# A change to a kernel

A Trainium2 kernel in raw Bass. Each change is traced through the code before it is run; then its result is given, and at the end why.

## The inputs

From the reference program:

~~~python
D_MODEL = 1024
BATCH = 1
SEQ = 256
DEPTH = 1
CHUNK = 64
CONV_WIDTH = 1024
CONV_K = 3
SSM_WIDTH = 512
SSM_GROUP = 16
SSM_GROUPS = SSM_WIDTH // SSM_GROUP
SSM_STATE = 64
DT_MIN = 1e-3
DT_MAX = 1e-1
N_BRANCHES = 2
IN_COLS = 3 * CONV_WIDTH + SSM_WIDTH + N_BRANCHES * D_MODEL
N_EXPERT_GROUPS = 4
EXPERTS_PER_GROUP = 8
N_EXPERTS = N_EXPERT_GROUPS * EXPERTS_PER_GROUP
EXPERT_FF = 512
TOP_K_INNER = 2
EPS = 1e-6
kernel_name = "hybrid_conv_s5_hiermoe_block"
_drawn_inputs = setup_inputs
def setup_inputs(seed: int = 0) -> dict:
    key = jax.random.key(seed)
    ks = jax.random.split(key, 24)
    f32 = jnp.float32
    nrm = lambda k, shape, scale: jax.random.normal(k, shape, f32) * scale
    L_, D = DEPTH, D_MODEL
    G, N, H = SSM_GROUPS, SSM_STATE, SSM_GROUP
    return {
        "x": nrm(ks[0], (BATCH, SEQ, D), 1.0),
        "norm_mix": 1.0 + nrm(ks[1], (L_, D), 0.01),
        "w_in": nrm(ks[2], (L_, D, IN_COLS), D ** -0.5),
        "conv_w": nrm(ks[3], (L_, CONV_K, 1, CONV_WIDTH), CONV_K ** -0.5),
        "conv_b": nrm(ks[4], (L_, CONV_WIDTH), 0.01),
        "w_conv_out": nrm(ks[5], (L_, CONV_WIDTH, D), CONV_WIDTH ** -0.5),
        "ssm_a_re": -0.5 + nrm(ks[6], (L_, G, N), 0.01),
        "ssm_a_im": jnp.pi * jnp.arange(N, dtype=f32)[None, None, :] + nrm(ks[7], (L_, G, N), 0.01),
        "ssm_log_dt": jax.random.uniform(ks[8], (L_, G), f32, math.log(DT_MIN), math.log(DT_MAX)),
        "ssm_b_re": nrm(ks[9], (L_, G, N, H), (2 * H) ** -0.5),
        "ssm_b_im": nrm(ks[10], (L_, G, N, H), (2 * H) ** -0.5),
        "ssm_c_re": nrm(ks[11], (L_, G, H, N), (2 * N) ** -0.5),
        "ssm_c_im": nrm(ks[12], (L_, G, H, N), (2 * N) ** -0.5),
        "ssm_d": nrm(ks[13], (L_, SSM_WIDTH), 1.0),
        "w_glu_a": nrm(ks[14], (L_, SSM_WIDTH, D), SSM_WIDTH ** -0.5),
        "w_glu_b": nrm(ks[15], (L_, SSM_WIDTH, D), SSM_WIDTH ** -0.5),
        "gate_bias": nrm(ks[16], (L_, N_BRANCHES, D), 0.01),
        "w_o": nrm(ks[17], (L_, D, D), D ** -0.5),
        "norm_ffn": 1.0 + nrm(ks[18], (L_, D), 0.01),
        "w_route_group": nrm(ks[19], (L_, D, N_EXPERT_GROUPS), D ** -0.5),
        "b_route_group": nrm(ks[20], (L_, N_EXPERT_GROUPS), 0.01),
        "w_route_expert": nrm(ks[21], (L_, D, N_EXPERTS), D ** -0.5),
        "b_route_expert": nrm(ks[22], (L_, N_EXPERTS), 0.01),
        "w_gate": nrm(jax.random.fold_in(ks[23], 0), (L_, N_EXPERTS, D, EXPERT_FF), D ** -0.5),
        "w_up": nrm(jax.random.fold_in(ks[23], 1), (L_, N_EXPERTS, D, EXPERT_FF), D ** -0.5),
        "w_down": nrm(jax.random.fold_in(ks[23], 2), (L_, N_EXPERTS, EXPERT_FF, D), EXPERT_FF ** -0.5),
        "norm_final": 1.0 + nrm(jax.random.fold_in(ks[23], 3), (D,), 0.01),
    }
def setup_inputs(seed=0):
    import zlib
    import numpy as np
    out = dict(_drawn_inputs(seed))
    spreads = {}
    factors = {'conv_b': 3.541,
     'ssm_a_re': 64.0,
     'ssm_log_dt': 16.452,
     'ssm_b_re': 25.32,
     'ssm_b_im': 17.075,
     'ssm_c_im': 12.059,
     'gate_bias': 8.0,
     'norm_ffn': 2.712,
     'b_route_group': 3.612,
     'b_route_expert': 8.0,
     'norm_final': 34.49,
     'ssm_a_im': 4.196,
     'ssm_c_re': 8.0}
    for name, (base, spread) in spreads.items():
        noise = np.random.default_rng([zlib.crc32(name.encode()), seed]).standard_normal(out[name].shape)
        drawn = base * np.exp(spread * noise) if base else spread * noise
        out[name] = __import__('jax').numpy.asarray(drawn.astype(out[name].dtype))
    for name, factor in factors.items():
        out[name] = (out[name] * factor).astype(out[name].dtype)
    return out
~~~

## The kernel

This version passes the check below. Parts that the changes do not touch are left out, as marked.

~~~python
from contextlib import ExitStack
import concourse.bass as bass
from concourse import mybir
D = 1024
T = 256
P = 128
KD = D // P
TB = T // P
SSM = 512
YB = SSM // P
GROUPS, STATE, GH = 32, 64, 16
ST = GROUPS * STATE // P
NEG, EG, NE = 4, 8, 32
FF = 512
KF = FF // P
EPS = 1e-6
UNIT = 4096
RING = 8
MIX_UNITS = 17
SLOTS = 32
PACK = P // SLOTS
PACKS = NE // PACK
PACK_UNITS = 12
BODY_PACKS = 2
BODY_UNITS = BODY_PACKS * PACK_UNITS
BODIES = PACKS // BODY_PACKS
ROUNDS = T // SLOTS
UNSELECTED = 1.0e4
TWO_PI = 6.283185307179586
PI_HI, PI_MID = 6.28125, 0.0019350051879882812
PI_LO = TWO_PI - PI_HI - PI_MID
ROUNDER = 12582912.0
PI_CLAMP = 3.1415925
EULER = 2.718281828459045
MASKED = -1.0e30
R_GMIX, R_CONVW, R_CONVB, R_GATEB, R_SSMD, R_ARE, R_AIM, N_ROWS = 0, 8, 32, 40, 56, 60, 76, 92
EVEN_BANKS, ODD_BANKS = (0, 1, 4, 5), (2, 3, 6, 7)
N_MAIN = 48
S5_LAG = 2
def mixer_schedule():
    order, step = [], 0
    for g in range(N_MAIN):
        order.append(("main", g))
        if g >= 4 and g % 2 == 0 and step < ST + S5_LAG:
            order.append(("s5", step))
            step += 1
    while step < ST + S5_LAG:
        order.append(("s5", step))
        step += 1
    return order
def block_kernel(nc, x_in, norm_mix, w_in, conv_w, conv_b, w_conv_out, a_re, a_im, log_dt, b_re, b_im,
# ... lines 52 to 56 left out
    ALU = mybir.AluOpType
    ACT = mybir.ActivationFunctionType
    AX = mybir.AxisListType
    SCHEDULE = mixer_schedule()
    ctx = ExitStack()
    with ctx:
        def sb(name, shape, dt=f32):
            return ctx.enter_context(nc.sbuf_tensor(name, shape, dt))
        def sem(name):
            return ctx.enter_context(nc.semaphore(name))
# ... lines 67 to 70 left out
        ident = sb("ident", [P, P])
        ones = sb("ones", [P, P])
        s5c = sb("s5c", [P, 16, ST])
        dt_t = sb("dt_t", [P, ST])
        eul = sb("eul", [P, ST])
        par_i = sb("par_i", [P, 1], i32)
        par = sb("par", [P, 2])
        ptmp = sb("ptmp", [P, 2, ST, 8])
        stat = sb("stat", [P, 12])
        halfneg = sb("halfneg", [P, 2])
        wr = sb("wr", [P, KD, NEG + NE])
        br = sb("br", [P, NEG + NE])
        rs = sb("rs", [P, 16, TB])
        iota = sb("iota", [P, NE])
        slot_no = sb("slot_no", [P, SLOTS])
        member = sb("member", [P, TB, NE], bf16)
        upper16 = sb("upper16", [P, P], bf16)
        ones16 = sb("ones16", [P, P], bf16)
        cnt_f = sb("cnt_f", [P, 1])
        most = sb("most", [P, 1], i32)
        def region(name, n):
            flat = sb(name, [P, n])
            def view(at, *shape):
                size = 1
                for d in shape:
                    size *= d
                assert at + size <= n
                names = "abcd"[:len(shape)]
                form = f"p ({' '.join(names)}) -> p {' '.join(names)}"
                return flat[:, at:at + size].rearrange(form, **dict(zip(names, shape)))
            return view
        x_region = region("x_region", UNIT)
        hT = x_region(TB * D, KD, T)
        x_sb = x_region(0, TB, D)
# ... lines 105 to 130 left out
        g_fin = y_region(0, D)
        conv_region = region("conv_region", 8 * T + 8)
        xs = conv_region(0, 2, T)
        v_sb = conv_region(2 * T, 2, T + 2)
        ct = conv_region(4 * T + 4, 2, T)
        gate = conv_region(6 * T + 4, 2, T)
        rt = conv_region(0, TB, 12, NE)
        sel = conv_region(768, TB, PACK, SLOTS)
        wsel = conv_region(1024, TB, PACK, SLOTS)
        wselT = conv_region(1280, TB, P)
        weight = conv_region(1536, TB, NE)
        rank = conv_region(1600, TB, NE)
        s5_region = region("s5_region", UNIT)
        BT = s5_region(0, YB, 2, P)
        CT = s5_region(1024, 2, YB, P)
# ... lines 146 to 152 left out
        bank = [ctx.enter_context(nc.psum_tensor(f"bank{i}", [P, 512], f32)) for i in range(8)]
# ... lines 154 to 176 left out
        hT_act = sem("hT_act")
        hT_dve = sem("hT_dve")
# ... lines 179 to 212 left out
        wo_psum = sem("wo_psum")
        x2_ready = sem("x2_ready")
        xg_dve = sem("xg_dve")
        xg_pool = sem("xg_pool")
        h2_ready = sem("h2_ready")
        h2T_psum = sem("h2T_psum")
        logits_psum = sem("logits_psum")
        expin_ready = sem("expin_ready")
        exp_ready = sem("exp_ready")
        member_ready = sem("member_ready")
        rank_psum = sem("rank_psum")
        most_ready = sem("most_ready")
        sel_ready = sem("sel_ready")
        wsel_ready = sem("wsel_ready")
# ... lines 227 to 245 left out
        EXTRAS = 3
        order = [(MIX_UNITS + i) % RING for i in range(BODY_UNITS)]
        SLOT_OF = [RING, RING + 1] + order[:RING] + [RING + 2] + order[RING:BODY_UNITS - EXTRAS]
        slots = [(ring[:, i, :], loaded[i]) for i in range(RING)]
        slots += list(zip((extra0, extra1, extra2), extra_in))
        MIX_FILLS = [len(range(i, MIX_UNITS, RING)) for i in range(RING)] + [0] * EXTRAS
        def last_in_slot(v):
            earlier = [w for w in range(v) if SLOT_OF[w] == SLOT_OF[v]]
            later = [w for w in range(BODY_UNITS) if SLOT_OF[w] == SLOT_OF[v]]
            return earlier[-1] if earlier else later[-1] - BODY_UNITS
        def mix_slot(u):
            return ring[:, u % RING, :]
        def mix_loaded(eng, u):
            eng.wait_ge(loaded[u % RING], 16 * (u // RING + 1))
        def w8(u):
            return mix_slot(u).rearrange("p (k n) -> p k n", k=KD)
        def w4(u):
            return mix_slot(u).rearrange("p (k n) -> p k n", k=4)
        U_U, U_XBC, U_CO, U_GA, U_GB, U_GLUB, U_GLUA, U_WO = 0, 1, 7, 9, 11, 13, 14, 15
        def psum_half(i):
            return bank[i // 2][:, (i % 2) * T:(i % 2) * T + T]
        def scaled_half(b, h):
            half = slice(512 * h, 512 * h + 512)
            return (h2[:, b, :, 64 * h:64 * h + 64].rearrange("p k q -> p q k"),
                    x_sb[:, b, half].rearrange("p (q k) -> p q k", k=KD),
                    g_ffn[:, half].rearrange("p (q k) -> p q k", k=KD))
        block = ctx.enter_context(nc.Block())
        @block.sync
        def _(sp):
            def in_cols(c0):
                return w_in[0].rearrange("(k p) n -> p k n", p=P)[:, :, c0:c0 + 512]
# ... lines 277 to 284 left out
            for r, n, src in ((R_GMIX, KD, norm_mix[0]), (R_CONVW, 3 * KD, conv_w[0].rearrange("a b c -> (a b c)")),
                              (R_CONVB, KD, conv_b[0]), (R_GATEB, 2 * KD, gate_bias[0].rearrange("a c -> (a c)")),
                              (R_SSMD, YB, ssm_d[0]), (R_ARE, ST, a_re[0].rearrange("g n -> (g n)")),
                              (R_AIM, ST, a_im[0].rearrange("g n -> (g n)"))):
                sp.dma_start(rows[r:r + n, :], src.rearrange("(r c) -> r c", c=P)).then_inc(rows_in, 16)
            sp.dma_start(logdt_row[:], log_dt[0:1, :]).then_inc(rows_in, 16)
            for u, src in enumerate(sources):
                if u == 1:
                    for i, part in enumerate((b_re, b_im)):
                        sp.dma_start(bld[:, i], part[0].rearrange("(t g) n h -> (g n) t h", g=2)).then_inc(b_in, 16)
                    for i, part in enumerate((c_re, c_im)):
                        sp.dma_start(cld[:, i], part[0].rearrange("(b g) h n -> (g h) b n", g=8)).then_inc(c_in, 16)
                if u == 5:
                    sp.dma_start(wr[:, :, 0:NEG], w_rg[0].rearrange("(p k) n -> p k n", p=P)).then_inc(route_in, 16)
                    sp.dma_start(wr[:, :, NEG:], w_re[0].rearrange("(p k) n -> p k n", p=P)).then_inc(route_in, 16)
                    sp.dma_start(br[:, 0:NEG], b_rg.to_broadcast([P, NEG])).then_inc(route_in, 16)
                    sp.dma_start(br[:, NEG:], b_re_.to_broadcast([P, NE])).then_inc(route_in, 16)
                if u >= RING:
                    sp.wait_ge(units_used, u - RING + 1)
                sp.dma_start(mix_slot(u).rearrange("p (k n) -> p k n", k=src.shape[1]), src).then_inc(loaded[u % RING], 16)
            gate_v = w_gate[0].rearrange("e (p k) n -> p e (k n)", p=P)
            up_v = w_up[0].rearrange("e (p k) n -> p e (k n)", p=P)
            down_v = w_down[0].rearrange("e (p c) n -> p e (c n)", p=P)
            def load_round(bodies_before):
                with sp.Fori(0, BODIES) as it:
                    for v in range(BODY_UNITS):
                        pk, w = v // PACK_UNITS, v % PACK_UNITS
                        dst, landed = slots[SLOT_OF[v]]
                        first = it * (BODY_PACKS * PACK) + pk * PACK
                        last = last_in_slot(v)
                        if SLOT_OF[v] == RING + 2:
                            sp.wait_ge(logits_psum, 1)
                            sp.wait_ge(h2_ready, TB)
                        elif last < 0 and SLOT_OF[v] < RING:
                            sp.wait_ge(units_used, MIX_UNITS - RING + v - 1)
                        sp.wait_ge(expert_units, (bodies_before + it + 1) * BODY_UNITS + (last + 1))
                        if w < 8:
                            view = gate_v if w % 2 == 0 else up_v
                            src = view[:, bass.ds(first, PACK), (w // 2) * 1024:(w // 2 + 1) * 1024]
                        else:
                            src = down_v[:, bass.ds(first, PACK), (w - 8) * D:(w - 7) * D]
                        sp.dma_start(dst.rearrange("p (e n) -> p e n", e=PACK), src).then_inc(landed, 16)
            sp.wait_ge(s_ready, ST)
            sp.wait_ge(q_used, ST)
            load_round(0)
            sp.wait_ge(most_ready, 1)
            most_r = sp.value_load(most[0:1, 0:1], min_val=0, max_val=T)
            with sp.Fori(1, ROUNDS) as rnd:
                with sp.If(most_r > rnd * SLOTS):
                    load_round(rnd * BODIES)
            for b, done in ((1, out_dve), (0, out_act)):
                sp.wait_ge(done, 1)
                sp.dma_start(out[0, b * P:(b + 1) * P, :], x_sb[:, b, :]).then_inc(stored, 16)
            sp.wait_ge(stored, 16 * TB)
        @block.gpsimd
        def _(pool):
            steps = [0]
            def link(ins):
                steps[0] += 1
                ins.then_inc(pool_step, 1)
                pool.wait_ge(pool_step, steps[0])
            nc.gpsimd.memset(halfneg[:], -0.5)
            nc.gpsimd.memset(eul[:], EULER)
            nc.gpsimd.memset(ones[:], 1.0)
            nc.gpsimd.memset(ones16[:], 1.0)
            nc.gpsimd.memset(zb, 0.0)
            nc.gpsimd.memset(v_sb, 0.0)
            nc.gpsimd.memset(lowT[:, 1], 0.0)
            nc.gpsimd.memset(highT[:, 1], 0.0)
            nc.gpsimd.memset(lowT[:, 0], 1.0)
            nc.gpsimd.memset(highT[:, 0], 1.0)
            link(nc.gpsimd.memset(ident[:], 0.0))
            nc.gpsimd.affine_select(out=ident[:], in_=ident[:], compare_op=ALU.not_equal, fill=1.0, base=0,
# ... lines 358 to 362 left out
            nc.gpsimd.iota(slot_no[:], pattern=[[1, SLOTS]], base=0, channel_multiplier=0,
                           allow_small_or_imprecise_dtypes=True).then_inc(slots_moved, 1)
            nc.gpsimd.iota(par_i[:], pattern=[[0, 1]], base=0, channel_multiplier=1).then_inc(consts, 1)
            pool.wait_ge(meansq, 1)
            nc.gpsimd.tensor_tensor(stat[:, 4:6], stat[:, 2:4], halfneg[:], ALU.pow).then_inc(rstd, 1)
            pool.wait_ge(cols_ready, 2)
            nc.gpsimd.tensor_tensor(dt_t[:], eul[:], s5c[:, 0, :], ALU.pow).then_inc(dt_ready, 1)
            pool.wait_ge(expo_ready, 1)
            nc.gpsimd.tensor_tensor(s5c[:, 2, :], eul[:], s5c[:, 1, :], ALU.pow).then_inc(rho_ready, 1)
            pool.wait_ge(powers_ready, 1)
            def rotations(b):
                if b >= 2:
                    pool.wait_ge(rot_used, b - 1)
                lo = [lowT[:, i, 4 * b:4 * b + 4, :].unsqueeze(2).to_broadcast([P, 4, 16, 16]) for i in range(2)]
                hi = [highT[:, i, 4 * b:4 * b + 4, :].unsqueeze(3).to_broadcast([P, 4, 16, 16]) for i in range(2)]
                o = [rot[:, b % 2, i].rearrange("p t (h l) -> p t h l", l=16) for i in range(2)]
                tmp = rtmp.rearrange("p t (h l) -> p t h l", l=16)
                nc.gpsimd.tensor_tensor(o[0], lo[0], hi[0], ALU.mult)
                link(nc.gpsimd.tensor_tensor(tmp, lo[1], hi[1], ALU.mult))
                link(nc.gpsimd.tensor_tensor(o[0], o[0], tmp, ALU.subtract))
                nc.gpsimd.tensor_tensor(o[1], lo[0], hi[1], ALU.mult)
                link(nc.gpsimd.tensor_tensor(tmp, lo[1], hi[0], ALU.mult))
                nc.gpsimd.tensor_tensor(o[1], o[1], tmp, ALU.add).then_inc(rot_ready, 1)
                pool.wait_ge(rot_ready, b + 1)
            def state_sums(t):
                s, sp = s_sb[:, t % 4], sprod[:, t % 2]
                pool.wait_ge(q_ready, t + 1)
                nc.gpsimd.tensor_tensor(s[:, 0, :], s[:, 0, :], sp[:, 1, :], ALU.subtract)
                nc.gpsimd.tensor_tensor(s[:, 1, :], s[:, 1, :], sp[:, 0, :], ALU.add).then_inc(s_ready, 1)
            rotations(0)
            rotations(1)
            for t in range(ST):
                state_sums(t)
                if t % 4 == 3 and t // 4 + 2 < YB:
                    rotations(t // 4 + 2)
            pool.wait_ge(ffn_in, 16)
            for b in range(TB):
                pool.wait_ge(x2_ready, 2 * b + 1)
                nc.gpsimd.tensor_tensor(*scaled_half(b, 0), ALU.mult).then_inc(xg_pool, 1)
            for n in range(2):
                pool.wait_ge(meansq, 2 + n)
                nc.gpsimd.tensor_tensor(stat[:, 4:6], stat[:, 2:4], halfneg[:], ALU.pow).then_inc(rstd, 1)
        @block.scalar
        def _(act):
            steps = [0]
            def link(ins):
                steps[0] += 1
                ins.then_inc(act_step, 1)
                act.wait_ge(act_step, steps[0])
            for b in range(TB):
                act.dma_start(x_sb[:, b, :], x_in[0, b * P:(b + 1) * P, :]).then_inc(x_in_s[b], 16)
            for b in range(TB):
                act.wait_ge(x_in_s[b], 16)
                if b:
                    act.wait_ge(sumsq, b)
                nc.scalar.activation(hT[:, 0:4, :].rearrange("p k t -> p (k t)"), x_sb[:, b, :], ACT.Square, accum_out=stat[:, b:b + 1]).then_inc(sumsq, 1)
            act.wait_ge(cols_psum, 1)
            nc.scalar.activation(cols[:, 0:N_ROWS], bank[0][:, 0:N_ROWS], ACT.Copy).then_inc(cols_ready, 1)
# ... lines 421 to 425 left out
            for k in EVEN_BANKS:
                act.wait_ge(hT_psum, k - k % 2 + 2)
                nc.scalar.activation(hT[:, k, :], psum_half(8 + k), ACT.Copy,
                                     scale=cols[:, R_GMIX + k:R_GMIX + k + 1]).then_inc(hT_act, 1)
            act.wait_ge(angle_ready, 1)
            nc.scalar.activation(s5c[:, 5, :], s5c[:, 4, :], ACT.Sin)
# ... lines 432 to 463 left out
            def s5(t):
                if t >= 6 and (t - 6) % 4 == 0:
                    gelu((t - 6) // 4)
                if t == ST + S5_LAG - 1:
                    gelu(YB - 1)
            def gelu(b):
                act.wait_ge(ypre_ready, b + 1)
                nc.scalar.activation(yT[:, b, :], yT[:, b, :], ACT.Gelu_apprx_tanh).then_inc(y_ready, 1)
# ... lines 472 to 475 left out
            for b in range(TB):
                act.dma_start(x_sb[:, b, :], x_in[0, b * P:(b + 1) * P, :]).then_inc(x_in_s[b], 16)
            act.dma_start(g_ffn, norm_ffn.to_broadcast([P, D])).then_inc(ffn_in, 16)
            act.wait_ge(ga_used, KD)
            for n in range(KD):
# ... lines 481 to 484 left out
            act.wait_ge(glu_psum, 2 * KD)
            act.dma_start(g_fin, norm_final.unsqueeze(0).to_broadcast([P, D])).then_inc(fin_in, 16)
            for b in range(TB):
                act.wait_ge(x2_ready, 2 * (b + 1))
                act.wait_ge(sumsq, 2 + b)
                nc.scalar.activation(y_sb, x_sb[:, b, :], ACT.Square, accum_out=stat[:, b:b + 1]).then_inc(sumsq, 1)
            for k in EVEN_BANKS:
                act.wait_ge(h2T_psum, k - k % 2 + 2)
                nc.scalar.activation(hT[:, k, :], psum_half(8 + k), ACT.Copy).then_inc(hT_act, 1)
            act.wait_ge(h2T_psum, KD)
            act.wait_ge(rstd, 2)
            for b in range(TB):
                nc.scalar.activation(h2[:, b], h2[:, b], ACT.Copy, scale=stat[:, 4 + b:5 + b]).then_inc(h2_ready, 1)
            for n in range(2):
# ... lines 499 to 501 left out
                else:
                    ins = nc.scalar.activation(rs[:, 9, :], rs[:, 8, :], ACT.Exp)
                ins.then_inc(exp_ready, 1)
            def experts(rnd):
                with act.Fori(0, BODIES) as it:
                    for pk in range(BODY_PACKS):
                        done = rnd * PACKS + it * BODY_PACKS + (pk + 1)
                        act.wait_ge(gather_psum, done * 2 - 1)
                        nc.scalar.activation(xT[:, 0:4, :], bank[6][:].rearrange("p (k s) -> p k s", k=4),
                                             ACT.Copy).then_inc(xT_act, 1)
                        act.wait_ge(wselT_psum, done)
                        nc.scalar.activation(wselT, bank[5][:, 0:TB * P].rearrange("p (b t) -> p b t", b=TB),
                                             ACT.Copy).then_inc(wselT_ready, 1)
                        act.wait_ge(up_psum, done)
                        nc.scalar.activation(silu, bank[4][:], ACT.Silu).then_inc(silu_ready, 1)
                        act.wait_ge(actT_psum, done)
                        nc.scalar.activation(actT, bank[4][:].rearrange("p (c s) -> p c s", c=KF),
                                             ACT.Copy).then_inc(actT_ready, 1)
                        act.wait_ge(down_psum, done)
                        nc.scalar.activation(y_sb[:, 0:512], bank[6][:], ACT.Copy).then_inc(y_act, 1)
            experts(0)
            act.wait_ge(most_ready, 1)
            most_r = act.value_load(most[0:1, 0:1], min_val=0, max_val=T)
            with act.Fori(1, ROUNDS) as rnd:
                with act.If(most_r > rnd * SLOTS):
                    experts(rnd)
            act.wait_ge(moe_psum, 1)
            for b in range(TB):
                for h in range(2):
                    i = 2 * b + h
                    if b == 1:
                        act.wait_ge(fg_ready, h + 1)
# ... lines 534 to 536 left out
            act.wait_ge(fg_ready, 4)
            nc.scalar.activation(x_sb[:, 0, :], x_sb[:, 0, :], ACT.Copy, scale=stat[:, 4:5]).then_inc(out_act, 1)
        @block.vector
        def _(dve):
            steps = [0]
            def link(ins):
                steps[0] += 1
                ins.then_inc(dve_step, 1)
                dve.wait_ge(dve_step, steps[0])
            V = nc.vector
            def mean_square():
                V.tensor_scalar(stat[:, 2:4], stat[:, 0:2], 1.0 / D, EPS, ALU.mult, ALU.add).then_inc(meansq, 1)
# ... lines 549 to 551 left out
            for b in range(TB):
                V.tensor_scalar(xn[:, b, :], x_sb[:, b, :], stat[:, 4 + b:5 + b], None, ALU.mult).then_inc(xn_ready, 1)
            dve.wait_ge(cols_ready, 2)
            dve.wait_ge(dt_ready, 1)
            are, aim = cols[:, R_ARE:R_ARE + ST], cols[:, R_AIM:R_AIM + ST]
            def c(i):
                return s5c[:, i, :]
# ... lines 559 to 562 left out
            for part in (PI_HI, PI_MID, PI_LO):
                link(V.scalar_tensor_tensor(c(3), c(7), -part, c(3), ALU.mult, ALU.add))
            V.tensor_scalar(c(4), c(3), PI_CLAMP, -PI_CLAMP, ALU.min, ALU.max).then_inc(angle_ready, 1)
            for k in ODD_BANKS:
                dve.wait_ge(hT_psum, k - k % 2 + 2)
                V.tensor_scalar(hT[:, k, :], psum_half(8 + k), cols[:, R_GMIX + k:R_GMIX + k + 1], None, ALU.mult)\
                    .then_inc(hT_dve, 1)
            dve.wait_ge(consts, 2)
            link(V.tensor_scalar(par_i[:], par_i[:], 4, 1, ALU.logical_shift_right, ALU.bitwise_and))
# ... lines 572 to 609 left out
            def power(i, k, tbl):
                return tbl[:, i, :, k:k + 1]
# ... lines 612 to 646 left out
            def conv(j):
                s = j % 2
                w = [cols[:, R_CONVW + KD * i + j:R_CONVW + KD * i + j + 1] for i in range(3)]
                dve.wait_ge(xs_ready, j + 1)
                dve.wait_ge(xbc_psum, 3 * j + 3)
                link(V.tensor_tensor(v_sb[:, s, 2:T + 2], bank[2 * s + 1][:, T:2 * T], xs[:, s, :], ALU.mult))
                link(V.tensor_scalar(ct[:, 0, :], v_sb[:, s, 2:T + 2], w[2], cols[:, R_CONVB + j:R_CONVB + j + 1],
                                     ALU.mult, ALU.add))
                link(V.scalar_tensor_tensor(ct[:, 1, :], v_sb[:, s, 1:T + 1], w[1], ct[:, 0, :], ALU.mult, ALU.add))
                link(V.scalar_tensor_tensor(ct[:, 0, :], v_sb[:, s, 0:T], w[0], ct[:, 1, :], ALU.mult, ALU.add))
                V.tensor_tensor(z_sb[:, j, :], bank[2 * s + 1][:, 0:T], ct[:, 0, :], ALU.mult).then_inc(z_ready, 1)
                dve.wait_ge(z_ready, j + 1)
# ... lines 659 to 686 left out
            def y_pre(b):
                dve.wait_ge(q_used, 4 * b + 4)
                V.scalar_tensor_tensor(yT[:, b, :], uT[:, b, :], cols[:, R_SSMD + b:R_SSMD + b + 1],
                                       bank[6 + b % 2][:, 0:T], ALU.mult, ALU.add).then_inc(ypre_ready, 1)
            def main(g):
                if g < 24 and g % 3 == 2:
                    conv(g // 3)
                elif 32 <= g < 40:
                    n = g - 32
                    dve.wait_ge(ga_ready, n + 1)
                    V.tensor_tensor(mixed[:, n, :], mixed[:, n, :], gate[:, n % 2, :], ALU.mult).then_inc(ga_used, 1)
            def s5(t):
                if t < ST:
                    s5_step(t)
                if t >= 6 and (t - 6) % 4 == 0:
                    y_pre((t - 6) // 4)
                if t == ST + S5_LAG - 1:
                    y_pre(YB - 1)
# ... lines 705 to 716 left out
            for b in range(TB):
                dve.wait_ge(x_in_s[b], 32)
                for h in range(2):
                    xs_h = x_sb[:, b, 512 * h:512 * h + 512]
                    dve.wait_ge(wo_psum, 2 * b + h + 1)
                    V.tensor_tensor(xs_h, bank[4 + 2 * b + h][:], xs_h, ALU.add).then_inc(x2_ready, 1)
                dve.wait_ge(x2_ready, 2 * b + 2)
                V.tensor_tensor(*scaled_half(b, 1), ALU.mult).then_inc(xg_dve, 1)
            dve.wait_ge(sumsq, 4)
            mean_square()
            for k in ODD_BANKS:
                dve.wait_ge(h2T_psum, k - k % 2 + 2)
                V.tensor_copy(hT[:, k, :], psum_half(8 + k)).then_inc(hT_dve, 1)
            def per_token(ap, n):
                return ap.unsqueeze(2).to_broadcast([P, TB, n])
            def over_tokens(ap, n):
                return ap.unsqueeze(1).to_broadcast([P, TB, n])
            def rcol(i, n=NE):
                return rt[:, :, i, 0:n]
            def first_match(hot, values, best, n, tmp):
                link(V.tensor_tensor(tmp, values, per_token(best, n), ALU.is_equal))
                link(V.scalar_tensor_tensor(tmp, tmp, -64.0, over_tokens(iota[:, 0:n], n), ALU.mult, ALU.add))
                link(V.tensor_reduce(rs[:, 15, :], tmp, AX.X, ALU.min))
                link(V.tensor_tensor(hot, tmp, per_token(rs[:, 15, :], n), ALU.is_equal))
            dve.wait_ge(logits_psum, 1)
            dve.wait_ge(route_in, 64)
            logits = bank[4][:, 0:TB * (NEG + NE)].rearrange("p (b n) -> p b n", b=TB)
            dve.wait_ge(rstd, 2)
            for b in range(TB):
                r = stat[:, 4 + b:5 + b]
                V.scalar_tensor_tensor(rt[:, b, 2, 0:NEG], logits[:, b, 0:NEG], r, br[:, 0:NEG], ALU.mult, ALU.add)
                ins = V.scalar_tensor_tensor(rt[:, b, 3, :], logits[:, b, NEG:], r, br[:, NEG:], ALU.mult, ALU.add)
            link(ins)
            link(V.tensor_reduce(rs[:, 0, :], rcol(2, NEG), AX.X, ALU.max))
            V.tensor_tensor(rcol(0, NEG), rcol(2, NEG), per_token(rs[:, 0, :], NEG), ALU.subtract).then_inc(expin_ready, 1)
            first_match(rcol(4, NEG), rcol(2, NEG), rs[:, 0, :], NEG, rcol(5, NEG))
            link(V.tensor_scalar(rcol(5, NEG), rcol(4, NEG), -MASKED, MASKED, ALU.mult, ALU.add))
# ... lines 754 to 757 left out
            link(ins)
            link(V.tensor_reduce(rs[:, 1, :], rcol(6), AX.X, ALU.max))
            first_match(rcol(7), rcol(6), rs[:, 1, :], NE, rcol(9))
            link(V.scalar_tensor_tensor(rcol(6), rcol(7), 3.0 * MASKED, rcol(6), ALU.mult, ALU.add))
            link(V.tensor_reduce(rs[:, 2, :], rcol(6), AX.X, ALU.max))
            V.tensor_tensor(rs[:, 8, :], rs[:, 2, :], rs[:, 1, :], ALU.subtract).then_inc(expin_ready, 1)
            first_match(rcol(8), rcol(6), rs[:, 2, :], NE, rcol(9))
            V.tensor_tensor(member[:], rcol(7), rcol(8), ALU.add).then_inc(member_ready, 1)
            dve.wait_ge(exp_ready, 2)
            V.tensor_scalar(rs[:, 10, :], rs[:, 9, :], 1.0, None, ALU.add)
            link(V.tensor_reduce(rs[:, 11, :], rcol(1, NEG), AX.X, ALU.add))
            link(V.tensor_tensor(rs[:, 12, :], rs[:, 10, :], rs[:, 11, :], ALU.mult))
            link(V.reciprocal(rs[:, 13, :], rs[:, 12, :]))
            link(V.tensor_tensor(rs[:, 14, :], rs[:, 13, :], rs[:, 9, :], ALU.mult))
            V.tensor_tensor(rcol(9), rcol(7), per_token(rs[:, 13, :], NE), ALU.mult)
            link(V.tensor_tensor(rcol(10), rcol(8), per_token(rs[:, 14, :], NE), ALU.mult))
            V.tensor_tensor(weight, rcol(9), rcol(10), ALU.add)
            link(V.tensor_scalar(rcol(11), member[:], -UNSELECTED, UNSELECTED, ALU.mult, ALU.add))
            dve.wait_ge(rank_psum, 1)
            link(V.tensor_tensor(rank, rcol(11), bank[5][:, 0:2 * NE].rearrange("p (b n) -> p b n", b=TB), ALU.add))
            link(V.tensor_reduce(cnt_f[:], bank[5][:, 2 * NE:3 * NE], AX.X, ALU.max))
            V.tensor_copy(most[:], cnt_f[:]).then_inc(most_ready, 1)
            def experts(rnd):
                with dve.Fori(0, BODIES) as it:
                    for pk in range(BODY_PACKS):
                        done = rnd * PACKS + it * BODY_PACKS + (pk + 1)
                        first = it * (BODY_PACKS * PACK) + pk * PACK
                        shape = [P, TB, PACK, SLOTS]
                        dve.wait_ge(slots_moved, rnd + 1)
                        V.tensor_tensor(sel, slot_no[:].unsqueeze(1).unsqueeze(1).to_broadcast(shape),
                                        rank[:, :, bass.ds(first, PACK)].unsqueeze(3).to_broadcast(shape),
                                        ALU.is_equal).then_inc(sel_ready, 1)
                        dve.wait_ge(sel_ready, done)
                        V.tensor_tensor(wsel, sel,
                                        weight[:, :, bass.ds(first, PACK)].unsqueeze(3).to_broadcast(shape),
                                        ALU.mult).then_inc(wsel_ready, 1)
                        dve.wait_ge(gather_psum, done * 2)
                        V.tensor_copy(xT[:, 4:8, :], bank[7][:].rearrange("p (k s) -> p k s", k=4)).then_inc(xT_dve, 1)
                        dve.wait_ge(silu_ready, done)
                        dve.wait_ge(up_psum, done)
                        V.tensor_tensor(act_sb.rearrange("p c q -> p q c"),
                                        silu.rearrange("p (q c) -> p q c", c=KF),
                                        bank[5][:].rearrange("p (q c) -> p q c", c=KF), ALU.mult).then_inc(act_ready, 1)
                        dve.wait_ge(down_psum, done)
                        V.tensor_copy(y_sb[:, 512:D], bank[7][:]).then_inc(y_dve, 1)
                V.tensor_scalar(slot_no[:], slot_no[:], float(SLOTS), None, ALU.add).then_inc(slots_moved, 1)
            experts(0)
            dve.wait_ge(most_ready, 1)
            most_r = dve.value_load(most[0:1, 0:1], min_val=0, max_val=T)
            with dve.Fori(1, ROUNDS) as rnd:
                with dve.If(most_r > rnd * SLOTS):
                    experts(rnd)
            dve.wait_ge(moe_psum, 1)
            dve.wait_ge(fin_in, 16)
            for n, (b, h) in enumerate(((1, 0), (1, 1), (0, 0), (0, 1))):
                if b == 0:
                    dve.wait_ge(sumsq, 4 + h + 1)
                half = slice(512 * h, 512 * h + 512)
                V.tensor_tensor(x_sb[:, b, half], bank[2 * b + h][:], g_fin[:, half], ALU.mult).then_inc(fg_ready, 1)
            dve.wait_ge(sumsq, 8)
            link(V.tensor_tensor(stat[:, 0:2], stat[:, 6:10:2], stat[:, 7:11:2], ALU.add))
            mean_square()
            dve.wait_ge(rstd, 3)
            V.tensor_scalar(x_sb[:, 1, :], x_sb[:, 1, :], stat[:, 5:6], None, ALU.mult).then_inc(out_dve, 1)
        @block.tensor
        def _(pe):
            pe.sem_inc(expert_units, BODY_UNITS)
            MM = nc.tensor.matmul
            pe.wait_ge(consts, 1)
            pe.wait_ge(rows_in, 16 * 8)
            nc.tensor.transpose(bank[0][:, 0:N_ROWS], rows[:], ident[0:N_ROWS, 0:N_ROWS])
            MM(bank[0][:, 128:128 + GROUPS], ones[0:1, :], logdt_row[:], start=True, stop=True).then_inc(cols_psum, 1)
            for b in range(TB):
                pe.wait_ge(xn_ready, b + 1)
# ... lines 832 to 835 left out
            owed = [0]
            def project(dst, w, n, rhs, done, kn=KD, arrives=None):
                for k in range(kn):
                    if arrives is not None:
                        pe.wait_ge(arrives, k + 1)
                    ins = MM(dst, w[:, k, n * P:(n + 1) * P], rhs[:, k, :], start=k == 0, stop=k == kn - 1)
                    if k == 0 and owed[0]:
                        ins.then_inc(units_used, owed[0])
                        owed[0] = 0
                return ins.then_inc(done, 1)
            mix_loaded(pe, U_U)
            for i, k in enumerate(EVEN_BANKS + ODD_BANKS):
                pe.wait_ge(*((hT_act, i + 1) if i < 4 else (hT_dve, i - 3)))
                ins = MM(psum_half(4), w8(U_U)[:, k, 0:P], hT[:, k, :], start=i == 0, stop=i == KD - 1)
            ins.then_inc(u_psum, 1)
# ... lines 851 to 865 left out
            def main(g):
# ... lines 867 to 887 left out
                elif g < 40:
                    n = g - 32
                    pe.wait_ge(*((ya_ready, n + 5) if n < 4 else (ga_ready, n - 3)))
                    mix_loaded(pe, U_GA + n // 4)
                    project(bank[n % 4][:, 0:T], w8(U_GA + n // 4), n % 4, hT, ga_psum)
                else:
                    n = g - 40
                    pe.wait_ge(*((ga_ready, n + 5) if n < 4 else (gb_ready, n - 3)))
                    mix_loaded(pe, U_GB + n // 4)
                    project(bank[n % 4][:, 0:T], w8(U_GB + n // 4), n % 4, hT, gb_psum)
# ... lines 898 to 931 left out
            def project_out(k):
                pe.wait_ge(mixed_ready, k + 1)
                mix_loaded(pe, U_WO + k // 4)
                for b in range(TB):
                    for h in range(2):
                        ins = MM(bank[4 + 2 * b + h][:], mixed[:, k, b * P:(b + 1) * P],
                                 w4(U_WO + k // 4)[:, k % 4, 512 * h:512 * h + 512], start=k == 0, stop=k == KD - 1)
                        if k == KD - 1:
                            ins.then_inc(wo_psum, 1)
# ... lines 941 to 950 left out
                    pe.sem_inc(units_used, 3)
                if n >= 1:
                    project_out(n - 1)
            project_out(KD - 1)
            pe.wait_ge(wo_psum, 2 * TB)
            pe.sem_inc(units_used, 1)
            for b in range(TB):
                for h in range(2):
                    pe.wait_ge(x2_ready, 2 * b + h + 1)
                    MM(bank[2 * b + h][:], ident[:], x_sb[:, b, 512 * h:512 * h + 512], start=True, stop=True)
            for b in range(TB):
                pe.wait_ge(xg_pool, b + 1)
                pe.wait_ge(xg_dve, b + 1)
                for k in range(KD):
                    ins = nc.tensor.transpose(psum_half(8 + k)[:, b * P:(b + 1) * P], h2[:, b, k, :], ident[:])
                    if b == TB - 1:
                        ins.then_inc(h2T_psum, 1)
            pe.wait_ge(hT_act, KD)
            pe.wait_ge(hT_dve, KD)
            pe.wait_ge(route_in, 64)
            for b in range(TB):
                n = NEG + NE
                for k in range(KD):
                    ins = MM(bank[4][:, b * n:(b + 1) * n], hT[:, k, b * P:(b + 1) * P], wr[:, k, :],
                             start=k == 0, stop=k == KD - 1)
            ins.then_inc(logits_psum, 1)
            pe.wait_ge(member_ready, 1)
            MM(bank[5][:, 0:NE], upper16[:], member[:, 0, :], start=True, stop=True)
            MM(bank[5][:, NE:2 * NE], ones16[:], member[:, 0, :], start=True, stop=False)
            MM(bank[5][:, NE:2 * NE], upper16[:], member[:, 1, :], start=False, stop=True)
            MM(bank[5][:, 2 * NE:3 * NE], ones16[:], member[:, 0, :], start=True, stop=False)
            MM(bank[5][:, 2 * NE:3 * NE], ones16[:], member[:, 1, :], start=False, stop=True).then_inc(rank_psum, 1)
            def experts(rnd):
                with pe.Fori(0, BODIES) as it:
                    for pk in range(BODY_PACKS):
                        expert_pack(rnd, it, pk)
            def expert_pack(rnd, it, pk):
                done = rnd * PACKS + it * BODY_PACKS + (pk + 1)
                def unit(w):
                    v = pk * PACK_UNITS + w
                    slot = SLOT_OF[v]
                    dst, landed = slots[slot]
                    fills = (rnd * BODIES + it) * SLOT_OF.count(slot) + (MIX_FILLS[slot] + SLOT_OF[:v + 1].count(slot))
                    pe.wait_ge(landed, fills * 16)
                    return dst.rearrange("p (e n) -> p e n", e=PACK)
# ... lines 996 to 1048 left out
                for b in range(TB):
                    for h in range(2):
                        MM(bank[2 * b + h][:], wselT[:, b, :], y_sb[:, 512 * h:512 * h + 512],
                           start=False, stop=True, skip_group_check=True)
            experts(0)
            pe.wait_ge(most_ready, 1)
            most_r = pe.value_load(most[0:1, 0:1], min_val=0, max_val=T)
            with pe.Fori(1, ROUNDS) as rnd:
                with pe.If(most_r > rnd * SLOTS):
                    experts(rnd)
            MM(bank[4][:, 0:4], ident[:], ident[:, 0:4], start=True, stop=True).then_inc(moe_psum, 1)
_INS = ["x", "norm_mix", "w_in", "conv_w", "conv_b", "w_conv_out", "ssm_a_re", "ssm_a_im", "ssm_log_dt",
        "ssm_b_re", "ssm_b_im", "ssm_c_re", "ssm_c_im", "ssm_d", "w_glu_a", "w_glu_b", "gate_bias", "w_o",
        "norm_ffn", "w_route_group", "b_route_group", "w_route_expert", "b_route_expert", "w_gate", "w_up",
        "w_down", "norm_final"]
def kernel(**inputs):
    import numpy as np
    import concourse.bacc as bacc
    from concourse.bass_utils import run_bass_kernel_spmd
    nc = bacc.Bacc("TRN2", target_bir_lowering=False, num_devices=1, dynamic_dma_scratch_size=1024)
    arrays, args = {}, []
    for name in _INS:
        a = np.ascontiguousarray(inputs[name])
        arrays[f"in_{name}"] = a
        args.append(nc.dram_tensor(f"in_{name}", a.shape, mybir.dt.from_np(a.dtype), kind="ExternalInput").ap())
    args.append(nc.dram_tensor("out_dram", (1, T, D), mybir.dt.float32, kind="ExternalOutput").ap())
# ... lines 1075 to 1078 left out
~~~

## The check

Each version is built for the chip and then run in the instruction-level simulator with its race detector on. The run must end, and the outputs must be finite and agree with the reference within bounds. A version can fail by a data race, a semaphore race, a deadlock, NaN or inf, wrong values, a read of memory that it has not written, or a refusal by the build. The simulator fills memory that was never written with NaN and refuses most reads of bytes that still belong to an earlier tile.

## Change 1, to the kernel above

~~~diff
--- before.py
+++ after.py
@@ -36,6 +36,7 @@
 R_GMIX, R_CONVW, R_CONVB, R_GATEB, R_SSMD, R_ARE, R_AIM, N_ROWS = 0, 8, 32, 40, 56, 60, 76, 92
 EVEN_BANKS, ODD_BANKS = (0, 1, 4, 5), (2, 3, 6, 7)
 N_MAIN = 48
+N_LOGITS = NEG + NE
 S5_LAG = 2
 def mixer_schedule():
     order, step = [], 0
@@ -135,6 +136,7 @@
         ct = conv_region(4 * T + 4, 2, T)
         gate = conv_region(6 * T + 4, 2, T)
         rt = conv_region(0, TB, 12, NE)
+        lgT = conv_region(768, T)[0:N_LOGITS, :]
         sel = conv_region(768, TB, PACK, SLOTS)
         wsel = conv_region(1024, TB, PACK, SLOTS)
         wselT = conv_region(1280, TB, P)
@@ -216,7 +218,12 @@
         xg_pool = sem("xg_pool")
         h2_ready = sem("h2_ready")
         h2T_psum = sem("h2T_psum")
+        lgT_psum = sem("lgT_psum")
+        lgT_ready = sem("lgT_ready")
         logits_psum = sem("logits_psum")
+        residual_psum = sem("residual_psum")
+        group_sum = sem("group_sum")
+        weight_ready = sem("weight_ready")
         expin_ready = sem("expin_ready")
         exp_ready = sem("exp_ready")
         member_ready = sem("member_ready")
@@ -313,7 +320,7 @@
                         first = it * (BODY_PACKS * PACK) + pk * PACK
                         last = last_in_slot(v)
                         if SLOT_OF[v] == RING + 2:
-                            sp.wait_ge(logits_psum, 1)
+                            sp.wait_ge(residual_psum, 1)
                             sp.wait_ge(h2_ready, TB)
                         elif last < 0 and SLOT_OF[v] < RING:
                             sp.wait_ge(units_used, MIX_UNITS - RING + v - 1)
@@ -329,9 +336,10 @@
             load_round(0)
             sp.wait_ge(most_ready, 1)
             most_r = sp.value_load(most[0:1, 0:1], min_val=0, max_val=T)
-            with sp.Fori(1, ROUNDS) as rnd:
-                with sp.If(most_r > rnd * SLOTS):
-                    load_round(rnd * BODIES)
+            with sp.If(most_r > SLOTS):
+                with sp.Fori(1, ROUNDS) as rnd:
+                    with sp.If(most_r > rnd * SLOTS):
+                        load_round(rnd * BODIES)
             for b, done in ((1, out_dve), (0, out_act)):
                 sp.wait_ge(done, 1)
                 sp.dma_start(out[0, b * P:(b + 1) * P, :], x_sb[:, b, :]).then_inc(stored, 16)
@@ -395,11 +403,25 @@
                 state_sums(t)
                 if t % 4 == 3 and t // 4 + 2 < YB:
                     rotations(t // 4 + 2)
+            def route_weights():
+                P_ = nc.gpsimd
+                pool.wait_ge(exp_ready, 2)
+                link(P_.tensor_scalar(rs[:, 10, :], rs[:, 9, :], 1.0, None, ALU.add))
+                pool.wait_ge(group_sum, 1)
+                link(P_.tensor_tensor(rs[:, 12, :], rs[:, 10, :], rs[:, 11, :], ALU.mult))
+                link(P_.tensor_tensor(rs[:, 13, :], ones[:, 0:TB], rs[:, 12, :], ALU.divide))
+                link(P_.tensor_tensor(rs[:, 14, :], rs[:, 13, :], rs[:, 9, :], ALU.mult))
+                pool.wait_ge(member_ready, 1)
+                P_.tensor_tensor(rt[:, :, 9, :], rt[:, :, 7, :], rs[:, 13, :].unsqueeze(2).to_broadcast([P, TB, NE]), ALU.mult)
+                link(P_.tensor_tensor(rt[:, :, 10, :], rt[:, :, 8, :], rs[:, 14, :].unsqueeze(2).to_broadcast([P, TB, NE]), ALU.mult))
+                P_.tensor_tensor(weight, rt[:, :, 9, :], rt[:, :, 10, :], ALU.add).then_inc(weight_ready, 1)
             pool.wait_ge(ffn_in, 16)
             for b in range(TB):
                 pool.wait_ge(x2_ready, 2 * b + 1)
                 nc.gpsimd.tensor_tensor(*scaled_half(b, 0), ALU.mult).then_inc(xg_pool, 1)
             for n in range(2):
+                if n == 1:
+                    route_weights()
                 pool.wait_ge(meansq, 2 + n)
                 nc.gpsimd.tensor_tensor(stat[:, 4:6], stat[:, 2:4], halfneg[:], ALU.pow).then_inc(rstd, 1)
         @block.scalar
@@ -522,9 +544,10 @@
             experts(0)
             act.wait_ge(most_ready, 1)
             most_r = act.value_load(most[0:1, 0:1], min_val=0, max_val=T)
-            with act.Fori(1, ROUNDS) as rnd:
-                with act.If(most_r > rnd * SLOTS):
-                    experts(rnd)
+            with act.If(most_r > SLOTS):
+                with act.Fori(1, ROUNDS) as rnd:
+                    with act.If(most_r > rnd * SLOTS):
+                        experts(rnd)
             act.wait_ge(moe_psum, 1)
             for b in range(TB):
                 for h in range(2):
@@ -738,9 +761,11 @@
                 link(V.scalar_tensor_tensor(tmp, tmp, -64.0, over_tokens(iota[:, 0:n], n), ALU.mult, ALU.add))
                 link(V.tensor_reduce(rs[:, 15, :], tmp, AX.X, ALU.min))
                 link(V.tensor_tensor(hot, tmp, per_token(rs[:, 15, :], n), ALU.is_equal))
+            dve.wait_ge(lgT_psum, 1)
+            V.tensor_copy(lgT, bank[4][0:N_LOGITS, 0:T]).then_inc(lgT_ready, 1)
             dve.wait_ge(logits_psum, 1)
             dve.wait_ge(route_in, 64)
-            logits = bank[4][:, 0:TB * (NEG + NE)].rearrange("p (b n) -> p b n", b=TB)
+            logits = bank[4][:, T:T + TB * N_LOGITS].rearrange("p (b n) -> p b n", b=TB)
             dve.wait_ge(rstd, 2)
             for b in range(TB):
                 r = stat[:, 4 + b:5 + b]
@@ -763,18 +788,11 @@
             V.tensor_tensor(rs[:, 8, :], rs[:, 2, :], rs[:, 1, :], ALU.subtract).then_inc(expin_ready, 1)
             first_match(rcol(8), rcol(6), rs[:, 2, :], NE, rcol(9))
             V.tensor_tensor(member[:], rcol(7), rcol(8), ALU.add).then_inc(member_ready, 1)
-            dve.wait_ge(exp_ready, 2)
-            V.tensor_scalar(rs[:, 10, :], rs[:, 9, :], 1.0, None, ALU.add)
-            link(V.tensor_reduce(rs[:, 11, :], rcol(1, NEG), AX.X, ALU.add))
-            link(V.tensor_tensor(rs[:, 12, :], rs[:, 10, :], rs[:, 11, :], ALU.mult))
-            link(V.reciprocal(rs[:, 13, :], rs[:, 12, :]))
-            link(V.tensor_tensor(rs[:, 14, :], rs[:, 13, :], rs[:, 9, :], ALU.mult))
-            V.tensor_tensor(rcol(9), rcol(7), per_token(rs[:, 13, :], NE), ALU.mult)
-            link(V.tensor_tensor(rcol(10), rcol(8), per_token(rs[:, 14, :], NE), ALU.mult))
-            V.tensor_tensor(weight, rcol(9), rcol(10), ALU.add)
+            dve.wait_ge(exp_ready, 1)
+            V.tensor_reduce(rs[:, 11, :], rcol(1, NEG), AX.X, ALU.add).then_inc(group_sum, 1)
             link(V.tensor_scalar(rcol(11), member[:], -UNSELECTED, UNSELECTED, ALU.mult, ALU.add))
             dve.wait_ge(rank_psum, 1)
-            link(V.tensor_tensor(rank, rcol(11), bank[5][:, 0:2 * NE].rearrange("p (b n) -> p b n", b=TB), ALU.add))
+            V.tensor_tensor(rank, rcol(11), bank[5][:, 0:2 * NE].rearrange("p (b n) -> p b n", b=TB), ALU.add)
             link(V.tensor_reduce(cnt_f[:], bank[5][:, 2 * NE:3 * NE], AX.X, ALU.max))
             V.tensor_copy(most[:], cnt_f[:]).then_inc(most_ready, 1)
             def experts(rnd):
@@ -788,6 +806,7 @@
                                         rank[:, :, bass.ds(first, PACK)].unsqueeze(3).to_broadcast(shape),
                                         ALU.is_equal).then_inc(sel_ready, 1)
                         dve.wait_ge(sel_ready, done)
+                        dve.wait_ge(weight_ready, 1)
                         V.tensor_tensor(wsel, sel,
                                         weight[:, :, bass.ds(first, PACK)].unsqueeze(3).to_broadcast(shape),
                                         ALU.mult).then_inc(wsel_ready, 1)
@@ -804,9 +823,10 @@
             experts(0)
             dve.wait_ge(most_ready, 1)
             most_r = dve.value_load(most[0:1, 0:1], min_val=0, max_val=T)
-            with dve.Fori(1, ROUNDS) as rnd:
-                with dve.If(most_r > rnd * SLOTS):
-                    experts(rnd)
+            with dve.If(most_r > SLOTS):
+                with dve.Fori(1, ROUNDS) as rnd:
+                    with dve.If(most_r > rnd * SLOTS):
+                        experts(rnd)
             dve.wait_ge(moe_psum, 1)
             dve.wait_ge(fin_in, 16)
             for n, (b, h) in enumerate(((1, 0), (1, 1), (0, 0), (0, 1))):
@@ -954,32 +974,42 @@
             project_out(KD - 1)
             pe.wait_ge(wo_psum, 2 * TB)
             pe.sem_inc(units_used, 1)
-            for b in range(TB):
-                for h in range(2):
-                    pe.wait_ge(x2_ready, 2 * b + h + 1)
-                    MM(bank[2 * b + h][:], ident[:], x_sb[:, b, 512 * h:512 * h + 512], start=True, stop=True)
-            for b in range(TB):
+            def keep_clock(n):
+                for _ in range(n):
+                    MM(bank[7][:, 0:P], ident[:], ident[:], start=True, stop=True)
+            for b in range(TB):
+                pe.wait_ge(x2_ready, 2 * (b + 1))
                 pe.wait_ge(xg_pool, b + 1)
                 pe.wait_ge(xg_dve, b + 1)
                 for k in range(KD):
                     ins = nc.tensor.transpose(psum_half(8 + k)[:, b * P:(b + 1) * P], h2[:, b, k, :], ident[:])
                     if b == TB - 1:
                         ins.then_inc(h2T_psum, 1)
-            pe.wait_ge(hT_act, KD)
-            pe.wait_ge(hT_dve, KD)
             pe.wait_ge(route_in, 64)
-            for b in range(TB):
-                n = NEG + NE
-                for k in range(KD):
-                    ins = MM(bank[4][:, b * n:(b + 1) * n], hT[:, k, b * P:(b + 1) * P], wr[:, k, :],
-                             start=k == 0, stop=k == KD - 1)
-            ins.then_inc(logits_psum, 1)
+            for k in range(KD):
+                pe.wait_ge(*((hT_act, EVEN_BANKS.index(k) + 1) if k in EVEN_BANKS else (hT_dve, ODD_BANKS.index(k) + 1)))
+                if k == 0:
+                    pe.wait_ge(hT_act, 2)
+                ins = MM(bank[4][0:N_LOGITS, 0:T], wr[:, k, :], hT[:, k, :], start=k == 0, stop=k == KD - 1)
+            ins.then_inc(lgT_psum, 1)
+            for b in range(TB):
+                for h in range(2):
+                    ins = MM(bank[2 * b + h][:], ident[:], x_sb[:, b, 512 * h:512 * h + 512], start=True, stop=True)
+                    if (b, h) == (0, 0):
+                        pe.wait_ge(lgT_ready, 1)
+                        for c in range(TB):
+                            ins = nc.tensor.transpose(bank[4][:, T + c * N_LOGITS:T + (c + 1) * N_LOGITS],
+                                                      lgT[:, c * P:(c + 1) * P], ident[0:N_LOGITS, 0:N_LOGITS])
+                        ins.then_inc(logits_psum, 1)
+            ins.then_inc(residual_psum, 1)
+            keep_clock(14)
             pe.wait_ge(member_ready, 1)
             MM(bank[5][:, 0:NE], upper16[:], member[:, 0, :], start=True, stop=True)
             MM(bank[5][:, NE:2 * NE], ones16[:], member[:, 0, :], start=True, stop=False)
             MM(bank[5][:, NE:2 * NE], upper16[:], member[:, 1, :], start=False, stop=True)
             MM(bank[5][:, 2 * NE:3 * NE], ones16[:], member[:, 0, :], start=True, stop=False)
             MM(bank[5][:, 2 * NE:3 * NE], ones16[:], member[:, 1, :], start=False, stop=True).then_inc(rank_psum, 1)
+            keep_clock(7)
             def experts(rnd):
                 with pe.Fori(0, BODIES) as it:
                     for pk in range(BODY_PACKS):
@@ -1053,9 +1083,10 @@
             experts(0)
             pe.wait_ge(most_ready, 1)
             most_r = pe.value_load(most[0:1, 0:1], min_val=0, max_val=T)
-            with pe.Fori(1, ROUNDS) as rnd:
-                with pe.If(most_r > rnd * SLOTS):
-                    experts(rnd)
+            with pe.If(most_r > SLOTS):
+                with pe.Fori(1, ROUNDS) as rnd:
+                    with pe.If(most_r > rnd * SLOTS):
+                        experts(rnd)
             MM(bank[4][:, 0:4], ident[:], ident[:, 0:4], start=True, stop=True).then_inc(moe_psum, 1)
 _INS = ["x", "norm_mix", "w_in", "conv_w", "conv_b", "w_conv_out", "ssm_a_re", "ssm_a_im", "ssm_log_dt",
         "ssm_b_re", "ssm_b_im", "ssm_c_re", "ssm_c_im", "ssm_d", "w_glu_a", "w_glu_b", "gate_bias", "w_o",
~~~

### Trace

1. The hunks in order.
   - `N_LOGITS` = 36.
   - `lgT` = conv_region floats 768..1024, partitions 0..35.
   - Six semaphores: `lgT_psum`, `lgT_ready`, `residual_psum`, `group_sum`, `weight_ready`, plus the kept `logits_psum`.
   - Sync: slot RING+2 waits on `residual_psum` instead of `logits_psum`. The later rounds sit under an outer `If(most_r > SLOTS)` (also on act, dve, pe).
   - Pool: `route_weights()` computes `rs` rows 10, 12, 13, 14, `rt` rows 9 and 10, and `weight`.
   - DVE: copies bank 4 to `lgT`, reads logits at bank 4 columns 256..327, drops the weight chain, no longer links `rank`, and waits on `weight_ready`.
   - PE: residual matmuls into banks 0..3 move after the logits. The transposes get a new wait, the logits product is transposed, its `hT` waits change, and `keep_clock` writes bank 7.

2. `lgT` memory. `rt` takes 2*12*32 = 768 floats, 0..767, so `lgT` starts just above it. It shares bytes with `sel` (768..1023) and with `v_sb` (512..1027). `v_sb` is last read by DVE in `conv`, which ends with `dve.wait_ge(z_ready, j + 1)`, before the DVE copy. `sel` is written by DVE after `dve.wait_ge(logits_psum, 1)`, which fires once the PE transposes have read `lgT`. This closes.

3. Pool weights. Is `rt` row 9 still a DVE temporary when Pool writes it? `first_match(rcol(8), ..., rcol(9))` ends in a link, and `member_ready` is incremented by the following instruction. Pool waits `member_ready` 1 before writing row 9. Rows 7 and 8 are complete by then too.
   - `rs` row 9 comes from the second Exp, covered by `exp_ready` 2. Row 11 is covered by `group_sum` 1. Rows 10, 12, 13 and 14 have no other writer.
   - Each Pool step reading a previous result is linked. The one unlinked multiply precedes a linked one, and the wait on that one covers it too.
   - `weight` at 1536..1599 overlaps the tails of `ct` and `gate`, whose DVE readers precede `member_ready`. The reader `wsel` has `dve.wait_ge(weight_ready, 1)`.
   - Operands are SBUF only, shapes [P,2] and [P,2,32]. This closes.

4. Pool order and deadlock. `route_weights` runs at n = 1, after `rstd` reaches 2. Logits need `rstd` 2, then DVE feeds `expin_ready`, `member_ready` and `group_sum`. None waits on `rstd` 3, so no cycle appears.

5. `rank` without its link: the next linked reduce does not read it. `sel` reads it after further DVE instructions with waits on later ones, including the link on that reduce, which comes behind `rank` in the strict FIFO. The outer `If` tests the same `most` value on every engine. When `most` is at most 32 the inner test is false for all rnd from 1 to 7, so counts agree. These close.

6. PE transposes. The removed loop waited `x2_ready` for 2 * b + h + 1 = 1, 2, 3, 4 before any transpose. The new loop waits `pe.wait_ge(x2_ready, 2 * (b + 1))`, which is 2 at b = 0 and 4 at b = 1. Where do the b = 0 transposes write? `psum_half(8 + k)` is `bank[(8 + k) // 2]`: k = 0,1 bank 4; k = 2,3 bank 5; k = 4,5 bank 6; k = 6,7 bank 7. Columns are 0..127 or 256..383 at b = 0.
   - Who still needs banks 6 and 7? `project_out` leaves its result in `bank[4 + 2 * b + h]`, so token block 1 is in banks 6 and 7. DVE reads them in `V.tensor_tensor(xs_h, bank[4 + 2 * b + h][:], xs_h, ALU.add)` at b = 1, yielding `x2_ready` 3 and 4.

7. Could another wait order those reads before the b = 0 transposes?
   - `xg_dve` 1 is incremented by the `scaled_half(0, 1)` multiply, which DVE issues before its b = 1 iteration.
   - `xg_pool` 1 needs only `x2_ready` 1.
   - `wo_psum` 4 says PE finished writing, nothing about reading.
   
   With `x2_ready` = 2, `xg_dve` = 1 and `xg_pool` = 1, PE may write bank 6 columns 0..127 while DVE reads all 512 columns, or before it. No semaphore separates the two. The Trainium skill's PSUM page says TensorE write against VectorE read on one bank and quadrant is a collision, and lost residual values follow as well. The suspicion stands as a race.

8. Logits waits. PE waits `(hT_act, EVEN_BANKS.index(k) + 1)`, i.e. 1, 2, 3, 4 for k = 0, 1, 4, 5, and `(hT_dve, ...)` 1..4 for k = 2, 3, 6, 7. What values do these semaphores already hold? The mixer's four ACT copies and four DVE copies of `hT` raised each to 4, and PE waited for those before `u_psum`. The FFN copies raise them from 5 to 8, and the removed lines waited for `KD` = 8. Every new wait, the extra `hT_act` 2 included, is already met.
   - After its transposes PE can read `hT[:, 0, :]` while ACT writes it from `psum_half(8)`, and can write bank 4 columns 0..255 while ACT copies k = 0 and 1 out of bank 4. `h2T_psum` only orders the transposes before ACT. This is a second unordered pair, in both SBUF and PSUM.

9. Remaining places. `keep_clock(14)` writes bank 7 columns 0..127, which DVE copies out for k = 6. `lgT_ready` comes from a DVE instruction after all `ODD_BANKS` copies and PE waited on it, so that is closed. `keep_clock(7)` precedes the first gather into bank 7 on PE itself; expert_pack is partly left out, and nothing is claimed of it.
   - The logits transposes into bank 4 columns 256..327 follow `lgT_ready`, when DVE has read columns 0..255. The ACT copy of k = 1 in that half has no wait and joins the fault of step 8.
   - Slot RING+2 now waits on `residual_psum`, raised by the last residual matmul after every transpose, so the extra buffer refill stays later than before.

10. Weighing. The bank 6/7 overwrite comes first in time: PE's b = 0 transposes have no ordering against DVE's block-1 residual adds on any schedule. The stale `hT_act`/`hT_dve` thresholds follow. Wrong values would be a consequence, but the race detector should stop at the unordered accesses first. The forecast is a data race on PSUM.

Verdict before the run: it fails with a data race (chance of passing: 2 in 100).

### Result

The version was refused by the build.

~~~text
AssertionError: tensor_tensor on nc.gpsimd: divide with in0 dt.float32, in1 dt.float32 and out dt.float32 has no Pool-engine datapath: with a floating-point out the Pool engine runs only pow, or add, subtract and mult on floating-point inputs (neuron-cc: NCC_IBIR766 "the Pool engine only supports pow/add/subtract/mult for float TensorTensor", or NCC_IXCG966 / NCC_IXCG083 when in0 is a 32- or 64-bit integer); use nc.vector.tensor_tensor
  line 1106, in kernel: block_kernel(nc, *args)
  line 347, in block_kernel: @block.gpsimd
  line 424, in _: route_weights()
  line 412, in route_weights: link(P_.tensor_tensor(rs[:, 13, :], ones[:, 0:TB], rs[:, 12, :], ALU.divide))
~~~

## Trying a fix

The message rejects ALU.divide on float32 operands: Pool float tensor_tensor runs only pow, add, subtract and mult. Change 1 moved the V.reciprocal of rs row 12 to route_weights() as a divide at line 412. This repair supplies the reciprocal on Pool. halfneg holds -0.5 as [P, 2], so a linked pow and a square give it without undoing the move. No other printed Pool call divides. Three hidden faults are mended too. Steps 6 and 7 need x2_ready 4 before any transpose. Step 8 needs the four mixer increments added to each hT threshold, and 6 for both bank 4 copies. Dropping the DVE weight chain also removed every wait between the member write and the rcol(11) read; here a wait on member_ready 1 restores it.

~~~diff
--- before.py
+++ after.py
@@ -410,5 +410,6 @@
                 pool.wait_ge(group_sum, 1)
                 link(P_.tensor_tensor(rs[:, 12, :], rs[:, 10, :], rs[:, 11, :], ALU.mult))
-                link(P_.tensor_tensor(rs[:, 13, :], ones[:, 0:TB], rs[:, 12, :], ALU.divide))
+                link(P_.tensor_tensor(rs[:, 13, :], rs[:, 12, :], halfneg[:], ALU.pow))
+                link(P_.tensor_tensor(rs[:, 13, :], rs[:, 13, :], rs[:, 13, :], ALU.mult))
                 link(P_.tensor_tensor(rs[:, 14, :], rs[:, 13, :], rs[:, 9, :], ALU.mult))
                 pool.wait_ge(member_ready, 1)
@@ -791,4 +792,5 @@
             dve.wait_ge(exp_ready, 1)
             V.tensor_reduce(rs[:, 11, :], rcol(1, NEG), AX.X, ALU.add).then_inc(group_sum, 1)
+            dve.wait_ge(member_ready, 1)
             link(V.tensor_scalar(rcol(11), member[:], -UNSELECTED, UNSELECTED, ALU.mult, ALU.add))
             dve.wait_ge(rank_psum, 1)
@@ -979,5 +981,5 @@
                     MM(bank[7][:, 0:P], ident[:], ident[:], start=True, stop=True)
             for b in range(TB):
-                pe.wait_ge(x2_ready, 2 * (b + 1))
+                pe.wait_ge(x2_ready, 2 * TB)
                 pe.wait_ge(xg_pool, b + 1)
                 pe.wait_ge(xg_dve, b + 1)
@@ -988,7 +990,7 @@
             pe.wait_ge(route_in, 64)
             for k in range(KD):
-                pe.wait_ge(*((hT_act, EVEN_BANKS.index(k) + 1) if k in EVEN_BANKS else (hT_dve, ODD_BANKS.index(k) + 1)))
+                pe.wait_ge(*((hT_act, EVEN_BANKS.index(k) + 5) if k in EVEN_BANKS else (hT_dve, ODD_BANKS.index(k) + 5)))
                 if k == 0:
-                    pe.wait_ge(hT_act, 2)
+                    pe.wait_ge(hT_act, 6)
                 ins = MM(bank[4][0:N_LOGITS, 0:T], wr[:, k, :], hT[:, k, :], start=k == 0, stop=k == KD - 1)
             ins.then_inc(lgT_psum, 1)
~~~

Pow and mult are both in the message's allowed list, and row 12 lies between 1 and 8, so the square of its -0.5 power stays finite and close to the reciprocal. The added waits use counts that earlier work supplies: x2_ready reaches 4, both hT semaphores reach 8, member_ready reaches 1, so no cycle forms. The risk left is the nested runtime If around each Fori and the region sharing in left-out lines. A pass is likely. Chance of passing: 80 in 100.

The patched version passed the check.

The pass confirms that Pool accepts the pow and the square and that all hunks together suffice; no hunk was tested alone, and the patched version was not run on a chip. The patch cures the fault. Against "before any transpose": only bank 6 needs `x2_ready` 3 and bank 7 needs 4, so overlap on banks 4 and 5 is given up. Against "every wait": `dve.wait_ge(exp_ready, 1)` remained, not covering `member`.

## Why change 1 failed

The operation list of Pool's `tensor_tensor` decides the case, and it comes from the build's message. Before the change the reciprocal ran on DVE as `V.reciprocal`, and the printed Pool calls of `tensor_tensor` used only pow, mult, subtract and add. A positive x raised to -0.5 and squared is 1/x, so the value asked for is kept up to rounding.

On a chip. The build refuses this version, so no program exists and nothing reaches a chip.

The trace in hindsight. Step 3 went wrong. It closed the Pool chain on "Operands are SBUF only, shapes [P,2] and [P,2,32]" and left the ALU operations unchecked. The removed `V.reciprocal` was a hint; the exact operation list stands only in the message. Step 10 and the verdict therefore named the wrong failure: a data race needs a run, and the build refused the version first. Step 3 also has a harmless slip: `weight` at 1536..1599 overlaps the tail of `ct` (1028..1539) but the start of `gate` (from 1540), not its tail. Step 1 has one too: counted as in step 2, `lgT` is floats 768..1023, not 768..1024.

No run tested the faults of steps 6 to 8 alone. Both follow from the code, and the patched version has neither.

No step visited DVE's read of `member[:]` for `rcol(11)`. In the failing version the write is followed only by a wait on `exp_ready` and one unlinked reduce, and neither waits for `member`. The patched version waits for `member_ready` 1 there.

To carry over. When arithmetic moves from the Vector engine to Pool, check each ALU operation with its dtypes against what Pool accepts, as well as operand memory and ordering. A refusal by the build is met before any race found in the same version.
